# A change to a kernel

A Trainium2 kernel in raw Bass. Each change is traced through the code before it is run; then its result is given, and at the end why.

## The inputs

From the reference program:

~~~python
D_MODEL = 1024
BATCH = 1
SEQ = 128
DEPTH = 2
DEC_BATCH = 1
DEC_SEQ = 256
PAST_LEN = 128
GRID_W = 64
N_HEADS = 8
QK_NOPE = 64
QK_ROPE = 32
QK_DIM = QK_NOPE + QK_ROPE
V_DIM = 64
Q_LORA = 384
KV_LORA = 256
ROPE_THETA = 10000.0
Q_BLOCK = 128
LRU_WIDTH = 1024
LRU_BLOCKS = 8
LRU_BW = LRU_WIDTH // LRU_BLOCKS
CONV_W = 4
LRU_C = 8.0
FF_HIDDEN = -(-8 * D_MODEL // (3 * 256)) * 256
N_MOD = 6
EPS = 1e-6
OFF_KV = Q_LORA
OFF_KR = OFF_KV + KV_LORA
OFF_LX = OFF_KR + QK_ROPE
OFF_LG = OFF_LX + LRU_WIDTH
OFF_MG = OFF_LG + LRU_WIDTH
IN_COLS = OFF_MG + 2 * D_MODEL
kernel_name = "hybrid_mla_rglru_diffusion_step"
~~~

The reference program's inputs, by name, type and shape:

~~~text
x_prompt: float32 [1, 128, 1024]
x_sample: float32 [1, 256, 1024]
cache_ckv: float32 [1, 2, 128, 256]
cache_krope: float32 [1, 2, 128, 32]
state_lru_fwd: float32 [1, 2, 1024]
state_lru_bwd: float32 [1, 2, 1024]
c: float32 [1, 1024]
c_ctx: float32 [1024]
w_mod: float32 [2, 1024, 6144]
b_mod: float32 [2, 6144]
g_pre_mix: float32 [2, 1024]
g_post_mix: float32 [2, 1024]
g_pre_ffn: float32 [2, 1024]
g_post_ffn: float32 [2, 1024]
w_in: float32 [2, 1024, 4768]
g_q: float32 [2, 384]
w_q_up: float32 [2, 384, 768]
g_kv: float32 [2, 256]
w_kv_up: float32 [2, 256, 1024]
w_o_mla: float32 [2, 512, 1024]
conv_w: float32 [2, 4, 1024]
conv_b: float32 [2, 1024]
w_rg: float32 [2, 2, 8, 128, 128]
b_rg: float32 [2, 2, 1024]
w_ig: float32 [2, 2, 8, 128, 128]
b_ig: float32 [2, 2, 1024]
lru_lambda: float32 [2, 2, 1024]
w_o_lru: float32 [2, 1024, 1024]
w_out: float32 [2, 1024, 1024]
w_ffn_in: float32 [2, 1024, 5632]
w_ffn_out: float32 [2, 2816, 1024]
~~~

## The kernel

This version passes the check below. Parts that the changes do not touch are left out, as marked.

~~~python
from contextlib import ExitStack
import numpy as np
import concourse.bass as bass
from concourse import mybir
P = 128
D = 1024
DEPTH = 2
PAST = 128
HEADS = 8
NOPE, ROPE, VD = 64, 32, 64
QK = NOPE + ROPE
QL, KVL = 384, 256
LRU = 1024
FF = 2816
NMOD = 6
GRID_W = 64
EPS = 1e-6
TP, TS = 128, 256
T = TP + TS
TK = T + PAST
C = D // P
FC = FF // P
# ... lines 23 to 30 left out
F = mybir.dt.float32
FR = mybir.dt.float32r
ALU = mybir.AluOpType
ACT = mybir.ActivationFunctionType
AX = mybir.AxisListType
EXP_LN = "natural_log_exp_and_others"
GROUPS = ((0, slice(0, TP)), (1, slice(TP, T)))
# ... lines 38 to 47 left out
NA = sum(k for _, k in ROWS_A.values())
NB = sum(k for _, k in ROWS_B.values())
MODS = ((6, "qk", "st_qkv"), (7, "gg1", "small"), (8, "m2a", "outs"), (9, "m1a", "outs"), (4, "m1b", None), (5, "ol1", None))
SUMMED = (10, 0, 2)
LATE = (6, 8)
EARLY = 4
# ... lines 54 to 58 left out
TILES = (1, 2, 0)
FIRST_LOADS = ((0, 2, 0, 512), (0, 4, 512, 256), (2, 2, 0, 512), (4, 2, 0, 512), (4, 4, 512, 256), (6, 2, 0, 512),
# ... lines 61 to 66 left out
        self.job, self.kc, self.cols, self.split, self.parts = job, kc, cols, split, parts
def plan_loads():
    loads = []
    def mod(r, quarters):
# ... lines 71 to 73 left out
        if (job, i) in SUM_AT:
            r, k = SUM_AT[job, i]
            loads.append(Load(("sum", r), 1, 1024, False, [("rows", "w_mod", k, 1, r * 512, 1024, 0)]))
    def w(job, name, c0, cols=512, chunks=(2, 2, 2, 2), second=None, gates_after=None):
        k0 = 0
# ... lines 79 to 148 left out
        self.sem, self.known = sem, known
# ... lines 150 to 152 left out
    def step(self, *label, by=1, layer=None):
        self.count += by
        if label:
            self.also(*label, layer=layer)
        return self.sem, by
# ... lines 158 to 163 left out
def program(nc, A, plan):
    new_plan = {}
    with ExitStack() as ctx:
        def sb(name, shape, dt=F):
            return ctx.enter_context(nc.sbuf_tensor(name, shape, dt))
        def sem(name):
            return ctx.enter_context(nc.semaphore(name))
# ... lines 171 to 179 left out
        act_at = -(-nc.sbuf_base // 32) * 32
        sb("act", [P, 2 * C * T])
        hh = nc.alloc_sbuf_tensor_at("act_high", [P, C, T], FR, offset=act_at)
# ... lines 183 to 188 left out
        ident = sb("ident", [P, P])
# ... lines 190 to 199 left out
        par = sb("par", [P, NA + NB])
        mod = sb("mod", [P, NMOD * C, 2])
        scale1 = sb("scale1", [P, C, 2])
        scale2 = sb("scale2", [P, C, 2])
        ss = sb("sums", [P, 24])
# ... lines 205 to 207 left out
        def total(r, g):
            if r == 6:
                return late_sums[:, g, :]
            if r == EARLY:
                return early_sums[:, g, :]
            if (r, g) == (2, 1):
                return partials[:, :]
            flat, at = (qkv_flat, 0) if r >= 8 else (y_flat, 1024 * r)
            return flat[:, at + 1024 * g:at + 1024 * g + 1024]
        cs = sb("cs", [P, C, 32])
        partials = sb("mod_partial", [P, 1024])
        partial = [partials[:, 512 * i:512 * i + 512] for i in range(2)]
        fold = sb("mod_fold", [P, 2])
        lam = [sb(f"lam{i}", [P, 2 * C]) for i in range(6)]
        half_decay, ndecay = lam[4], lam[5]
        hst = sb("hst", [P, 2, C])
        epsc = sb("epsc", [P, 2])
        sq_all = sb("sq", [P, 4, T])
        sq = [sq_all[:, i, :] for i in range(4)]
        squares_out = [sq_all[:, :, :].rearrange("p c t -> p (c t)")[:, 512 * i:512 * i + 512] for i in range(3)]
        t = [sb(f"t{i}", [P, T]) for i in range(2)]
        rstd = sb("rstd", [P, T])
        latent_sq = [*(q[:, :] for q in sq), rstd[:, :]]
        negmax = sb("negmax", [P, 2])
        psums = sb("psums", [P, 2])
        prec = sb("prec", [P, 2])
        def region(name, at, shape, dt=F):
            return nc.alloc_sbuf_tensor_at(name, shape, dt, offset=arena_at + at)
        TB = T * 4
        hidh = region("hid_high", 0, [P, FC, T], FR)
        hidl = region("hid_low", FC * TB, [P, FC, T], FR)
# ... lines 239 to 270 left out
        gain_ffn = nc.alloc_sbuf_tensor_at("gain_ffn", [P, 2, D], F, offset=act_at + C * T * 4)
        ROWS = {which: [nc.alloc_sbuf_tensor_at(f"{name}_{which}", [P, 2, P], F, offset=at + 1024 * i)
                        for i, name in enumerate(("gain_bias", "gain_post", "gain_row"))]
# ... lines 274 to 280 stand in the diff
        late_sums = nc.alloc_sbuf_tensor_at("late_mod_sums", [P, 2, D], F, offset=act_at + 4096)
        gain_rows_out = nc.dram_tensor("gain_rows_out", [2 * DEPTH, 2, D], F, kind="Internal").ap()
        def qt(h):
# ... lines 284 to 288 left out
        ps = [ctx.enter_context(nc.psum_tensor(f"bank{i}", [P, 512], F)) for i in range(8)]
        tensor_done = steps("tensor_done")
        scalar_done = steps("scalar_done")
        vector_done = steps("vector_done")
# ... lines 293 to 296 left out
        cache_full = steps("cache_full")
        stored = steps("stored")
        gpsimd_done = steps("gpsimd_done")
        PE, AC, VE, GP = tensor_done, scalar_done, vector_done, gpsimd_done
        sync_passed = sem("sync_passed")
        start_load = sem("start_load")
        start_fold = sem("start_fold")
        start_const = sem("start_const")
        start_mod = [[sem(f"start_{name}{q}") for q in range(4)] for name in ("shift", "scale")]
        start_x = [sem(f"start_x{g}") for g in range(2)]
        start_pe = sem("start_pe")
        start_ac = sem("start_ac")
        start_gp = sem("start_gp")
        end_store = sem("end_store")
        def in_layer(l):
            def at(s, *label, prev=False):
                return s.sem, s.value(l - 1 if prev else l, *label)
            return at
        def last(l, s):
            return s.sem, s.count
# ... lines 317 to 352 left out
        def bank(job, b):
            return ps[4 * set_of[job] + b]
# ... lines 355 to 363 left out
        def runs(l, kind, r):
            if kind == "mod":
                return l == 0
            return r in GAINS["ffn"] or l + 1 < DEPTH
# ... lines 368 to 372 left out
            return [(r, k < 0) for r in jobs[k][1]]
        def first_rows(kind, q):
            return partials[:, 512 * (q % 2) + 256 * kind:512 * (q % 2) + 256 * kind + 256]
# ... lines 376 to 382 stand in the diff
        @block.sync
        def _(sp):
            sp.dma_start(cache_c[0:C, 0:P], A["c_ctx"].rearrange("(n p) -> n p", p=P)).then_inc(start_load, 16)
            sp.dma_start(cache_c[C:2 * C, 0:P], A["c"].rearrange("b (n p) -> (b n) p", p=P)).then_inc(start_load, 16)
            sp.dma_start(ident[:, :], A["ident"]).then_inc(start_load, 16)
            sp.dma_start(fold[:, :], A["fold"]).then_inc(start_fold, 16)
            sp.dma_start(x[:, 0, :], A["x_prompt"].rearrange("b t d -> (b t) d")).then_inc(start_x[0], 16)
            sp.dma_start(x[:, 1:3, :], A["x_sample"].rearrange("b (a p) d -> p (b a) d", p=P)).then_inc(start_x[1], 16)
            def first_mods(kind, q):
                c0 = D * kind + 256 * q
                sp.dma_start(first_mod[:, 2 * q + kind, :, :], A["w_mod"][0:1, :, c0:c0 + 256].rearrange("a (k p) n -> p (a k) n", p=P)
                             ).then_inc(start_mod[kind][q], 16)
            def constants_in():
                for buf, name in ((rot, "rot"), (rep, "rep"), (reprot, "reprot"), (cos, "cos"), (sin, "sin")):
                    sp.dma_start(buf[:, :], A[name]).then_inc(start_const, 16)
            for l in range(DEPTH):
# ... lines 399 to 401 left out
                def vector_rows(l):
                    if l > 0:
                        sp.wait_ge(*in_layer(l - 1)(PE, "par"))
                        sp.sem_inc(sync_passed, 1)
                    for dst, rows in ((rows_a, ROWS_A), (rows_b, ROWS_B)):
                        for name, (r0, k) in rows.items():
# ... lines 408 to 414 left out
                            sp.dma_start(dst[r0:r0 + k, :], src).then_inc(*rows_full.step(by=16))
                    rows_full.also("all", layer=l)
                def gain_inputs(which):
# ... lines 418 to 420 left out
                    bias = A["b_mod"][l:l + 1, 512 * r0:512 * r0 + D]
                    post = A["g_post_mix" if which == "mix" else "g_post_ffn"][l:l + 1, :]
# ... lines 423 to 428 left out
                def early_inputs():
                    sp.wait_ge(*at(VE, "y", "mix", 0, 1))
                    sp.sem_inc(sync_passed, 1)
                    bias = A["b_mod"][l + 1:l + 2, 512 * EARLY:512 * EARLY + D]
# ... lines 433 to 438 left out
                def early_rows():
# ... lines 440 to 442 left out
                    dst = gain_rows_out[s:s + 1, :, :].rearrange("s g (h b n) -> (s g) h b n", h=2, b=4)
# ... lines 444 to 447 left out
                def gain_rows(which):
# ... lines 449 to 451 left out
                    dst = gain_rows_out[s:s + 1, :, :].rearrange("s g (h b n) -> (s g) h b n", h=2, b=4)
# ... lines 453 to 492 left out
                for n, load in enumerate(LOADS):
# ... lines 494 to 534 left out
                    if l == 0 and n < len(FIRST_LOADS):
                        k0, kc, c0, cols = FIRST_LOADS[n]
                        parts = [("rows", "w_in", k0, kc, OFF_LX + c0, cols, 0)]
                    for part in parts:
                        if part[0] == "rows":
                            _, name, k0, kc, c0, cols, o = part
                            width = load.kc * load.cols // kc
                            dst = slot[:, 0:load.kc * load.cols].rearrange("p (k n) -> p k n", n=width)
# ... lines 543 to 545 left out
                        else:
                            _, name, d, n0, o = part
                            dst = slot[:, o:o + 256].rearrange("p (n e) -> p n e", e=P)
# ... lines 549 to 551 left out
            for a in TILES:
                for h in range(2):
                    half = slice(512 * h, 512 * h + 512)
                    sp.wait_ge(*in_layer(DEPTH - 1)(VE, "x", "ffn", a, h))
                    if a == 0:
                        dst = A["y_prompt"].rearrange("b t d -> (b t) d")[:, half]
                    else:
                        dst = A["y_sample"][0:1, P * (a - 1):P * a, half].rearrange("b p d -> (b p) d")
# ... lines 560 to 595 left out
        def _(pe):
# ... lines 597 to 610 left out
            for l in range(DEPTH):
# ... lines 612 to 614 left out
                def banks_free(job):
                    for (s, *label), prev in reads_before(job):
                        pe.wait_ge(*at(s, *label, prev=prev))
# ... lines 618 to 673 left out
                def mod_fold(r):
# ... lines 675 to 680 left out
                def row_sums(o, pairs):
                    last = 4 * len(pairs) - 1
                    for n, r in enumerate(pairs):
                        pe.wait_ge(*at(VE, "summed", r))
                        for i in range(2):
                            for g in range(2):
                                m = 4 * n + 2 * i + g
                                for b in range(4):
                                    ins = nc.tensor.matmul(o[32 * b:32 * b + 32, :], one_row[:, 31 - m:63 - m],
                                                           total(r, g)[:, 512 * i + P * b:512 * i + P * b + P], start=m == 0, stop=m == last,
                                                           skip_group_check=True)
                    return ins
                def early_sums_out():
                    pe.wait_ge(*at(VE, "summed", EARLY))
                    for i in range(2):
                        for g in range(2):
                            for b in range(4):
                                ins = nc.tensor.matmul(bank("fi5", i)[32 * b:32 * b + 32, T:512], one_row[:, 31 - g:63 - g],
                                                       total(EARLY, g)[:, 512 * i + P * b:512 * i + P * b + P], start=False, stop=g == 1,
                                                       skip_group_check=True)
                    ins.then_inc(*PE.step("early_sums"))
                def next_sums():
                    row_sums(bank("fo_b", 3)[:, 0:P], SUMMED[1:]).then_inc(*PE.step("next_sums"))
                def next_turned():
# ... lines 705 to 714 stand in the diff
                        pe.wait_ge(*at(VE, "partial", 5))
                        pe.wait_ge(*at(VE, "mix", 7))
                        for i, r in enumerate(GAINS[which]):
                            for b in range(4):
                                ins = nc.tensor.matmul(o[32 * b:32 * b + 32, P * i:P * i + P], rep[:, 0:32],
                                                       partial[PARTIAL[r]][:, P * b:P * b + P], start=True, stop=True,
                                                       skip_group_check=True)
                    else:
                        pe.wait_ge(*at(VE, "summed", 10))
                        for i, r in enumerate(GAINS[which]):
                            for g in range(2):
                                for b in range(4):
                                    ins = nc.tensor.matmul(o[32 * b:32 * b + 32, P * i:P * i + P], one_row[:, 31 - g:63 - g],
# ... lines 728 to 734 stand in the diff
                    def products(a, h, i):
                        n = loads[2 * i + h]
                        s = SIDX[n] % SPL
                        view = [w[:, :].rearrange("p (k n) -> p k n", n=512) for w in (wh[s], wl[s])]
                        toks = slice(P * a, P * a + P)
                        o = token_bank(job, a, h)[:, :]
                        for kk in range(2):
                            k = 2 * i + kk
                            nc.tensor.matmul(o, high[:, k, toks], view[0][:, kk, :], start=k == 0, stop=False)
                            nc.tensor.matmul(o, high[:, k, toks], view[1][:, kk, :], start=False, stop=False)
                            ins = nc.tensor.matmul(o, low[:, k, toks], view[0][:, kk, :], start=False, stop=k == 2 * pairs - 1)
                        return ins
                    for i in range(pairs - 2):
                        pe.wait_ge(*at(VE, "low", loads[2 * i]))
                        pe.wait_ge(*at(VE, ready, 2 * i + 1))
                        if i == 0:
                            for h in range(2):
                                pe.wait_ge(*at(VE, "low", loads[h]))
# ... lines 753 to 757 left out
                        else:
                            for h in range(2):
                                pe.wait_ge(*at(VE, "low", loads[2 * i + h]))
                                for a in TILES:
                                    ins = products(a, h, i)
                                ins.then_inc(*PE.step("used", loads[2 * i + h]))
                        if i in after:
                            after[i]()
                    for a in TILES:
                        for h in range(2):
                            for i in (pairs - 2, pairs - 1):
                                pe.wait_ge(*at(VE, ready, 2 * i + 1))
# ... lines 770 to 777 stand in the diff
                def turn_first(lp, pre, job):
                    atp = in_layer(lp)
                    for c in (0, 1):
                        turned(atp, pre, job, c, (1,), "turn_first", layer=lp)
                    for c in (0, 1):
                        turned(atp, pre, job, c, (2,), "turn_sample", layer=lp)
                    pe.wait_ge(*at(VE, "y", {"ffn": "mix", "mix": "ffn"}[pre], 0, 1))
                    for a in (1, 2):
# ... lines 786 to 793 stand in the diff
                        turned(atp, pre, job, c, (0,), "turned", layer=lp)
                    turn_next(lp, pre, job, 4)
                def turn_next(lp, pre, job, c):
                    atp = in_layer(lp)
                    pe.wait_ge(*atp(VE, "hfull", pre, c - (4 if c < 6 else 2)))
                    turned(atp, pre, job, c, TILES, "turned", layer=lp)
# ... lines 800 to 804 left out
                def first_product(kinds, q):
                    if q == 1:
                        pe.wait_ge(*at(AC, "moved", 6))
                    elif q > 1:
                        pe.wait_ge(*at(VE, "first", 1, q - 1))
                    for kind in kinds:
                        pe.wait_ge(start_mod[kind][q], 16)
                        o = first_sums(kind, q)
                        for k in range(C):
                            quad = slice(32 * (k % 4), 32 * (k % 4) + 32)
                            ins = nc.tensor.matmul(o[quad, :], cs[:, k, :], first_mod[:, 2 * q + kind, k, :], start=k < 4, stop=k >= 4,
# ... lines 816 to 832 stand in the diff
                    hooks = {16: lambda: first_product((0, 1), q + 1), 24: lambda: first_fold((0, 1), q + 1)} if q < 3 else {}
                    def product(o, weights, acts, c, last=False):
                        if count[0] in hooks:
                            hooks[count[0]]()
                        count[0] += 1
                        return nc.tensor.matmul(o[:, 0:T], weights, acts, start=last is None and c == 0, stop=bool(last))
                    for n, job, banks, base in ((FIRST_WIDE[q], "lx0", range(4), 0), (FIRST_PAIR[q // 2], "lx1", range(2), 0)):
                        s = n % SPL
                        k0, kc, _, cols = FIRST_LOADS[n]
                        high, low = ([w[:, 0:kc * cols].rearrange("p (k n) -> p k n", n=cols)] for w in (wh[s], wl[s]))
                        pe.wait_ge(*at(AC, "high", n))
                        for c in (2 * q, 2 * q + 1):
                            pe.wait_ge(*at(AC, "hh", "mix", c))
                            for g in banks:
                                product(bank(job, g), high[0][:, c - k0, P * g:P * g + P], hh[:, c, :], c, None)
                            pe.wait_ge(*at(VE, "low", n))
# ... lines 849 to 858 left out
                def first_rest():
                    for half, n in enumerate(FIRST_REST):
                        s = n % SPL
                        high, low = (w[:, :].rearrange("p (k n) -> p k n", n=256) for w in (wh[s], wl[s]))
# ... lines 863 to 879 left out
                if l == 0:
                    for a in range(3):
# ... lines 882 to 885 left out
                        for c in range(4):
                            turned(at, "mix", "fo", c, (a,), "turned" if a == 2 else f"turned{a}", layer=0)
                    pe.wait_ge(*at(rows_full, "all"))
                    nc.tensor.transpose(ps[0][:, 0:NA], rows_a[0:NA, :], ident[0:NA, 0:NA])
                    nc.tensor.transpose(ps[0][:, NA:NA + NB], rows_b[0:NB, :], ident[0:NB, 0:NB]).then_inc(*PE.step("par"))
                    first_fold((0,), 0)
                    def late_turned(c):
                        pe.wait_ge(*at(AC, "moved", (c - 4, c - 2)[c > 5]))
                        turned(at, "mix", "fo", c, range(3), "turned", layer=0)
                    late_turned(4)
# ... lines 896 to 903 stand in the diff
                    first_rest()
                else:
                    split_job("lx0", hh, hl, ready=(VE, "h", "mix"), ready_high=(AC, "hh", "mix"), between=turn_between(l, "mix", "fo", {3: (5,), 11: (6,), 15: (7,)}))
                    split_job("lx1", hh, hl)
                def gate_block(c):
# ... lines 909 to 911 left out
                    pe.wait_ge(*at(VE, "low", n))
                    banks_free(f"gate{c}")
# ... lines 914 to 933 left out
                def latent_norms():
                    banks_free("st_qkv")
                    pe.wait_ge(*at(VE, "latent_sum", "q"))
                    nc.tensor.matmul(bank("st_qkv", 0)[:, 0:T], ones[:, :], latent_sq[0], start=True, stop=True).then_inc(*PE.step())
                    pe.wait_ge(*at(VE, "latent_sum", "kv"))
# ... lines 939 to 944 stand in the diff
                    pe.wait_ge(start_const, 16 * 5)
                    mod_fold(7)
                    for k in range(KC):
                        nc.tensor.transpose(bank("small", 0)[:, k * P:k * P + P], cache_c[:, k * P:k * P + P], ident[:, :])
                    nc.tensor.transpose(bank("small", 1)[:, 0:P], cache_k[:, :, :].rearrange("p q r -> p (q r)"), ident[:, :]
# ... lines 950 to 1129 left out
                token_job("wo", hh, hl, "mix_low", {0: lambda: gain_sums("mix", "wo")} if l == 0 else {}, lambda: pe.wait_ge(*at(VE, "mix", 5)))
                turn_first(l, "ffn", "wo")
                for j in range(FC // 2):
                    split_job(f"fi{j}", hh, hl, ready=(VE, "h", "ffn") if j == 0 else None, ready_high=(AC, "hh", "ffn"),
                              between=turn_between(l, "ffn", "wo", {3: (5,), 11: (6,), 15: (7,)}) if j == 0 else None,
                              after={1: early_sums_out} if j == 5 and l + 1 < DEPTH else None)
                def output_sums():
# ... lines 1137 to 1144 stand in the diff
        def _(ac):
            ac.wait_ge(start_pe, 2)
            ac.wait_ge(start_gp, 7)
            nc.scalar.activation(cs[:, :, 0:2], ps[7][:, 0:2 * C].rearrange("p (g c) -> p c g", g=2), ACT.Silu
                                 ).then_inc(start_ac, 1)
            ac.sem_inc(AC.sem, 1)
            made = [0]
            used = [0, []]
            for l in range(DEPTH):
# ... lines 1154 to 1156 left out
                def highs(job, i, ahead=0, layer=l):
                    upto = layer * len(SPLIT) + SIDX[of_job(job)[i]] + ahead
                    while made[0] <= upto:
# ... lines 1160 to 1163 left out
                        ac.wait_ge(*atm(PE, "used", SPLIT[m - SPL], prev=m < SPL))
                        for high, w in pieces(LOADS[n], wh[m % SPL], raw[m % RAW]):
                            nc.scalar.activation(high, w, ACT.Copy).then_inc(*AC.step())
# ... lines 1167 to 1232 left out
                def inverse_root(which, src, n, dst=rstd):
# ... lines 1234 to 1236 left out
                    nc.scalar.activation(dst[:, :], dst[:, :], ACT.Exp, scale=-0.5).then_inc(*AC.step("rstd", which))
                def make_high(dst, src, label, *out):
                    ac.wait_ge(*label)
                    nc.scalar.activation(dst, src, ACT.Copy).then_inc(*AC.step(*out))
                def decay_power():
                    ac.wait_ge(*at(VE, "abslam"))
                    nc.scalar.activation(lam[0][:, :], lam[1][:, :], ACT.Exp, scale=-1.0).then_inc(*AC.step("explam"))
# ... lines 1244 to 1246 left out
                if l == 0:
# ... lines 1248 to 1253 left out
                    def move(chunks):
                        for c in chunks:
                            ac.wait_ge(*at(PE, "turned", "mix", c))
                            nc.scalar.activation(moved(c), turn_bank("fo", c)[:, 0:T], ACT.Copy).then_inc(*AC.step("moved", c))
# ... lines 1258 to 1263 stand in the diff
                        if q == 1:
# ... lines 1265 to 1273 stand in the diff
                else:
                    decay_power()
                    highs("lx1", 0)
                    decay_logarithm()
                highs("lx1", 3)
                def conv_centre(b):
                    for c in range(4 * b, 4 * b + 4):
                        ac.wait_ge(*at(PE, f"lx{b}", c % 4))
                        nc.scalar.activation(xc[:, c, :], bank(f"lx{b}", c % 4)[:, 0:T], ACT.Identity,
                                             scale=par_col("conv_w", 2 * C + c), bias=par_col("conv_b", c)
# ... lines 1284 to 1295 left out
                def lru_gates(b, after):
                    for j in range(4):
# ... lines 1298 to 1300 left out
                        for q in range(4):
                            ac.wait_ge(*at(PE, "gate", c, q))
                            dst = (r_ if q < 2 else i_)[:, q % 2, j, :]
                            nc.scalar.activation(dst, bank(f"gate{c}", q)[:, 0:T], ACT.Sigmoid,
                                                 bias=par_col("b_rg" if q < 2 else "b_ig", C * (q % 2) + c)
# ... lines 1306 to 1308 left out
                        for d in range(2):
                            nc.scalar.activation(tau[:, d, j, :], r_[:, d, j, :], ACT.Tanh,
                                                 scale=half_decay[:, C * d + c:C * d + c + 1]).then_inc(*AC.step())
# ... lines 1312 to 1481 left out
        def _(ve):
# ... lines 1483 to 1485 left out
            for l in range(DEPTH):
# ... lines 1487 to 1489 left out
                def own():
                    ve.wait_ge(*last(l, VE))
# ... lines 1492 to 1541 left out
                def mod_result(r):
# ... lines 1543 to 1545 left out
                    ve.wait_ge(*at(PE, "fold", r))
# ... lines 1547 to 1550 left out
                    rows = mod[:, 4 * r:4 * r + 4, :]
                    for g, o in enumerate(fold_tiles(r)):
                        nc.vector.tensor_reduce(rows[:, g, :], o.rearrange("p (q m) -> p m q", q=4)[:, 0:2, :], AX.X, ALU.add
                                                ).then_inc(*VE.step())
                    own()
                    bias = par[:, 4 * r:4 * r + 4].rearrange("p (g a) -> p g a", a=1).to_broadcast([P, 4, 2])
                    nc.vector.tensor_tensor(rows, rows, bias, ALU.add).then_inc(*VE.step("mod", r))
                def next_rows_out():
# ... lines 1559 to 1566 stand in the diff
                    nc.vector.tensor_tensor(mod[:, 4 * r:4 * r + 16, :].rearrange("p (r b) g -> p r b g", b=4), rows, bias, ALU.add
                                            ).then_inc(*VE.step())
                def next_mods():
                    ve.wait_ge(*at(PE, "next_turned"))
# ... lines 1571 to 1577 stand in the diff
                    ve.wait_ge(*at(PE, "gain_sums", which))
                    sums = bank(f"{job}_b", 2)[:, 0:2 * P].rearrange("p (h n) -> p h n", h=2)
                    nc.vector.tensor_tensor(row[:, :, :], sums, bias[:, :, :], ALU.add).then_inc(*VE.step())
                    own()
                    nc.vector.tensor_tensor(row[:, :, :], row[:, :, :], post[:, :, :], ALU.mult).then_inc(*VE.step("gain_rows", which))
                def early_rows():
                    bias, post, row = EARLY_ROWS
                    ve.wait_ge(*at(gain_full, "early_inputs"))
                    for i in range(2):
                        ve.wait_ge(*at(PE, "fi5", i))
                        nc.vector.tensor_tensor(row[:, i, :], bank("fi5", i)[:, T:512], bias[:, i, :], ALU.add).then_inc(*VE.step())
                    own()
                    nc.vector.tensor_tensor(row[:, :, :], row[:, :, :], post[:, :, :], ALU.mult).then_inc(*VE.step("early_rows"))
                def vec2(name):
                    return par_cols(name).rearrange("p (g a) -> p g a", a=1).to_broadcast([P, C, 2])
                def gain(dst, m, name, label, chunks=slice(0, C)):
                    own()
                    nc.vector.scalar_tensor_tensor(out=dst[:, chunks, :], in0=mod[:, m * C + chunks.start:m * C + chunks.stop, :], scalar=1.0,
                                                   in1=vec2(name)[:, chunks, :], op0=ALU.add, op1=ALU.mult).then_inc(*VE.step(*label))
                def shifted(pre, lp, job, dst_scale, shift, c, g):
                    toks = GROUPS[g][1]
                    src = moved(c) if (pre, lp) == ("mix", 0) else turn_bank(job, c)
                    nc.vector.tensor_scalar(t[c % 2][:, toks], src[:, toks], dst_scale[:, c, g:g + 1],
                                            mod[:, shift * C + c, g:g + 1], ALU.mult, ALU.add).then_inc(*VE.step())
                def normalise(pre, lp, job, next_job, dst_scale, shift, after, chunks=range(C), early=()):
                    atp = in_layer(lp)
                    def low(c):
# ... lines 1605 to 1634 left out
                def residual(job, post, pre, lp):
                    gains = GAIN[post]
                    def y(a, h):
                        half = slice(512 * h, 512 * h + 512)
                        ve.wait_ge(*at(AC, "ysq", post, a, h))
                        nc.vector.tensor_tensor(ytok[:, a, half], token_bank(job, a, h)[:, :], gains[:, min(a, 1), half], ALU.mult
                                                ).then_inc(*VE.step("y", post, a, h))
                    def add(a, h):
                        half = slice(512 * h, 512 * h + 512)
                        ve.wait_ge(*at(AC, "y_root", post, a))
                        ve.wait_ge(*at(VE, "y", post, a, h))
                        nc.vector.scalar_tensor_tensor(out=x[:, a, half], in0=ytok[:, a, half], scalar=ss[:, 18 + a:19 + a], in1=x[:, a, half],
                                                       op0=ALU.mult, op1=ALU.add).then_inc(*VE.step("x", post, a, h))
                    own()
                    ve.wait_ge(*at(gain_full, "spread", post))
                    for a in TILES:
                        if a == 0 and pre is not None:
                            scaled(pre, lp, 1)
                        y(a, 0)
# ... lines 1654 to 1661 stand in the diff
                        ve.wait_ge(*in_layer(lp)(AC, "first_half", pre))
                        nc.vector.tensor_scalar(ss[:, 15:16], ss[:, 6:7], 1.0 / D, EPS, ALU.mult, ALU.add
                                                ).then_inc(*VE.step("first_half", pre, layer=lp))
                def first_copy(kind, q):
                    ve.wait_ge(*at(PE, "first", kind, q))
                    nc.vector.tensor_copy(first_rows(kind, q), first_sums(kind, q)).then_inc(*VE.step("first", kind, q))
                def first_copies(q):
                    ve.wait_ge(*at(PE, "first", 1, q))
                    nc.vector.tensor_copy(partials[:, 512 * (q % 2):512 * (q % 2) + 512], ps[6][:, :]).then_inc(*VE.step("first", 0, q))
# ... lines 1671 to 1681 stand in the diff
                        shifted("mix", 0, "fo", scale1, 0, c, g)
                    VE.also("hfull", "mix", c)
                def first_low(c):
                    ve.wait_ge(*at(AC, "hh", "mix", c))
                    nc.vector.tensor_tensor(hl[:, c, :], t[c % 2][:, :], hh[:, c, :].bitcast(F), ALU.subtract
                                            ).then_inc(*VE.step("h", "mix", c))
                def decay_exponent():
                    nc.vector.tensor_scalar(lam[3][:, :], par_cols("lru_lambda"), -1.0, None, ALU.mult).then_inc(*VE.step())
                    own()
                    nc.vector.tensor_tensor(lam[1][:, :], lam[3][:, :], par_cols("lru_lambda"), ALU.max).then_inc(*VE.step("abslam"))
                def decay_sum():
                    ve.wait_ge(*at(AC, "explam"))
                    nc.vector.tensor_scalar(lam[2][:, :], lam[0][:, :], 1.0, None, ALU.add).then_inc(*VE.step("onelam"))
                def decay_result():
                    ve.wait_ge(*at(AC, "lnlam"))
                    own()
                    nc.vector.tensor_scalar(lam[2][:, :], lam[2][:, :], -1.0, TINY, ALU.add, ALU.add).then_inc(*VE.step())
                    nc.vector.tensor_scalar(lam[1][:, :], lam[1][:, :], TINY, None, ALU.add).then_inc(*VE.step())
# ... lines 1700 to 1705 left out
                    nc.vector.scalar_tensor_tensor(out=lam[3][:, :], in0=lam[3][:, :], scalar=0.0, in1=lam[0][:, :],
                                                   op0=ALU.max, op1=ALU.add).then_inc(*VE.step())
# ... lines 1708 to 1740 left out
                def xc_low(c):
                    ve.wait_ge(*at(AC, "xc_high", c))
                    nc.vector.tensor_tensor(xcl[:, c % 2, :], xc[:, c, :], xch[:, c % 2, :].bitcast(F), ALU.subtract
                                            ).then_inc(*VE.step("xc_low", c))
# ... lines 1745 to 1750 stand in the diff
                        for g, toks in GROUPS:
                            a, b = toks.start, toks.stop
                            dst = slice(a - min(off, 0), b - max(off, 0))
                            frm = slice(dst.start + off, dst.stop + off)
                            ve.wait_ge(VE.sem, VE.count - (1 if i else 0))
                            nc.vector.scalar_tensor_tensor(out=xc[:, c, dst], in0=lruh[:, c, frm], scalar=par_col("conv_w", tap * C + c),
                                                           in1=xc[:, c, dst], op0=ALU.mult, op1=ALU.add).then_inc(*VE.step())
                    VE.also("conv", c)
                def scans(c, j):
# ... lines 1760 to 1763 left out
                    for g, toks in GROUPS:
                        init = 0.0 if g == 0 else par_col("state_lru_fwd", c)
                        nc.vector.tensor_tensor_scan(tau[:, 0, j, toks], r_[:, 0, j, toks], i_[:, 0, j, toks], init,
                                                     ALU.mult, ALU.add).then_inc(*VE.step())
                    for g, toks in GROUPS:
                        init = 0.0 if g == 0 else par_col("state_lru_bwd", c)
                        nc.vector.tensor_tensor_scan(tau[:, 1, j, toks][:, ::-1], r_[:, 1, j, toks][:, ::-1],
                                                     i_[:, 1, j, toks][:, ::-1], init, ALU.mult, ALU.add).then_inc(*VE.step())
# ... lines 1772 to 1828 left out
                nc.vector.tensor_tensor(latent_sq[0], latent_sq[0], latent_sq[1], ALU.add).then_inc(*VE.step())
                nc.vector.tensor_tensor(latent_sq[QC], latent_sq[QC], latent_sq[QC + 1], ALU.add).then_inc(*VE.step("latent_sum", "kv"))
                own()
                nc.vector.tensor_tensor(latent_sq[0], latent_sq[0], latent_sq[2], ALU.add).then_inc(*VE.step("latent_sum", "q"))
# ... lines 1833 to 1839 left out
                gated(7)
                lows("m2a", 2)
                mod_partial(7)
# ... lines 1843 to 1848 stand in the diff
                input_scales(6)
                lows("m2b", 1)
                scans(5, 1)
                input_scales(7)
# ... lines 1853 to 1988 left out
                    nc.vector.tensor_tensor(ybuf[:, c, :], ybuf[:, c, :], t[c % 2][:, :], ALU.add).then_inc(*VE.step("mix", c))
# ... lines 1990 to 2003 left out
                def hid_low(c):
# ... lines 2005 to 2028 left out
                lows("fo", 10)
                gain_rows("ffn", "fo")
                if l + 1 < DEPTH:
                    next_rows_out()
                lows("fo", 15)
                if l + 1 < DEPTH:
                    next_mods()
# ... lines 2036 to 2042 stand in the diff
                    normalise("mix", l + 1, "fo", "lx0", scale1, 0, {1: 1, 3: 2, 5: 3}, early=(0, 1))
    return {n: s.labels for n, s in new_plan.items()}
_INS = ["x_prompt", "x_sample", "cache_ckv", "cache_krope", "state_lru_fwd", "state_lru_bwd", "c", "c_ctx", "w_mod", "b_mod",
        "g_pre_mix", "g_post_mix", "g_pre_ffn", "g_post_ffn", "w_in", "g_q", "w_q_up", "g_kv", "w_kv_up", "w_o_mla",
        "conv_w", "conv_b", "w_rg", "b_rg", "w_ig", "b_ig", "lru_lambda", "w_o_lru", "w_out", "w_ffn_in", "w_ffn_out"]
_OUTS = [("y_prompt", (1, TP, D)), ("y_sample", (1, TS, D)), ("new_ckv", (1, DEPTH, TP, KVL)),
         ("new_krope", (1, DEPTH, TP, ROPE)), ("new_lru_fwd", (1, DEPTH, LRU)), ("new_lru_bwd", (1, DEPTH, LRU))]
def constants():
# ... lines 2051 to 2062 left out
    return {"ident": np.eye(P, dtype=np.float32), "rot": np.kron(np.eye(k, dtype=np.float32), turn),
            "rep": np.tile(np.eye(ROPE, dtype=np.float32), (k, k)), "reprot": np.tile(turn, (k, k)),
            "fold": np.tile(np.eye(32, 2, dtype=np.float32), (P // 32, 1)), "cos": np.cos(ang).astype(np.float32), "sin": np.sin(ang).astype(np.float32)}
def tensors(nc, arrays):
    A = {n: nc.dram_tensor(f"in_{n}", a.shape, F, kind="ExternalInput").ap() for n, a in arrays.items()}
    A.update({n: nc.dram_tensor(f"out_{n}", shape, F, kind="ExternalOutput").ap() for n, shape in _OUTS})
# ... lines 2069 to 2080 left out
~~~

## The check

Each version is built for the chip and then run in the instruction-level simulator with its race detector on. The run must end, and the outputs must be finite and agree with the reference within bounds. A version can fail by a data race, a semaphore race, a deadlock, NaN or inf, wrong values, a read of memory that it has not written, or a refusal by the build. The simulator fills memory that was never written with NaN and refuses most reads of bytes that still belong to an earlier tile.

## Change 1, to the kernel above

~~~diff
--- before.py
+++ after.py
@@ -274,7 +274,7 @@
                 for which, at in (("mix", arena_at + keys_at), ("ffn", act_at))}
         GAIN = {"mix": gain_mix, "ffn": gain_ffn}
         next_rows = nc.alloc_sbuf_tensor_at("next_mod_rows", [P, P], F, offset=act_at + 3072)
-        late_rows = nc.alloc_sbuf_tensor_at("late_mod_rows", [P, P], F, offset=act_at + 3584)
+        late_rows = partials[:, 0:P]
         early_sums = region("early_mod_sums", 36 * TB, [P, 2, D])
         EARLY_ROWS = [region(f"early_{name}", 36 * TB + 8 * D + 1024 * i, [P, 2, P])
                       for i, name in enumerate(("gain_bias", "gain_post", "gain_row"))]
@@ -376,7 +376,7 @@
         def first_sums(kind, q):
             return ps[2 + kind][:, 0:256] if q == 0 else ps[6][:, 256 * kind:256 * kind + 256]
         def first_places(q):
-            return ps[1][:, 0:8] if q == 0 else ps[7][:, 0:8]
+            return ps[1] if q == 0 else ps[7]
         def moved(c):
             return qkv[:, c, :] if c < 6 else sq[c - 6]
         block = ctx.enter_context(nc.Block())
@@ -705,10 +705,10 @@
                     pe.wait_ge(*at(VE, "next_rows"))
                     nc.tensor.transpose(bank("fo_b", 3)[:, P:2 * P], next_rows[:, :], ident[:, :]).then_inc(*PE.step("next_turned"))
                 def late_sums_out():
-                    row_sums(bank("fo_b", 2)[:, T:512], LATE).then_inc(*PE.step("late_sums"))
+                    row_sums(bank("lx0", 3)[:, T:512], LATE).then_inc(*PE.step("late_sums"))
                 def late_rows_turned():
                     pe.wait_ge(*at(VE, "late_rows"))
-                    nc.tensor.transpose(bank("fo_b", 3)[:, T:512], late_rows[:, :], ident[:, :]).then_inc(*PE.step("late_turned"))
+                    nc.tensor.transpose(bank("st_qkv", 2)[:, 0:P], late_rows, ident[:, :]).then_inc(*PE.step("late_turned"))
                 def gain_sums(which, job):
                     o = bank(f"{job}_b", 2)
                     if which == "mix":
@@ -728,7 +728,7 @@
                                                            total(10, g)[:, 512 * i + P * b:512 * i + P * b + P], start=g == 0, stop=g == 1,
                                                            skip_group_check=True)
                     ins.then_inc(*PE.step("gain_sums", which))
-                def token_job(job, high, low, ready, after, begin_b, behind_first=None):
+                def token_job(job, high, low, ready, after, begin_b):
                     loads = of_job(job)
                     pairs = len(loads) // 2
                     banks_free(f"{job}_a")
@@ -770,8 +770,6 @@
                                 pe.wait_ge(*at(VE, "low", loads[2 * i + h]))
                                 ins = products(a, h, i)
                             ins.then_inc(*PE.step(job, a, h))
-                            if (a, h) == (TILES[0], 1) and behind_first is not None:
-                                behind_first()
                             if a == TILES[-1]:
                                 for i in (pairs - 2, pairs - 1):
                                     PE.also("used", loads[2 * i + h])
@@ -786,8 +784,10 @@
                         for c in (2, 3):
                             turned(atp, pre, job, c, (a,), f"turn{a}", layer=lp)
                     unread, acts = {"ffn": ("fi0", hh), "mix": ("lx0", hidh)}[pre]
-                    for i in range(10):
-                        nc.tensor.matmul(bank(unread, i % 4)[:, 0:T], acts[:, i % 2, 0:P], acts[:, 2 + i % 4, :], start=True, stop=True)
+                    if pre == "mix":
+                        late_sums_out()
+                    for i in range(10 if pre == "ffn" else 2):
+                        nc.tensor.matmul(bank(unread, i % 4 if pre == "ffn" else i % 3)[:, 0:T], acts[:, i % 2, 0:P], acts[:, 2 + i % 4, :], start=True, stop=True)
                     for c in range(4):
                         if c < 2:
                             pe.wait_ge(*atp(VE, "sample", pre, c))
@@ -816,17 +816,16 @@
                                                    skip_group_check=True)
                         ins.then_inc(*PE.step("first", kind, q))
                 def first_fold(kinds, q):
-                    pe.wait_ge(start_fold, 16)
                     if q == 1:
                         pe.wait_ge(*at(AC, "moved", 7))
                     elif q > 1:
                         pe.wait_ge(*at(VE, "added", 1, q - 1))
                     for kind in kinds:
                         pe.wait_ge(*at(VE, "first", kind, q))
-                        o = first_places(q)[:, 4 * kind:4 * kind + 4]
                         for g in range(2):
-                            ins = nc.tensor.matmul(o[:, 2 * g:2 * g + 2], first_rows(kind, q)[:, P * g:P * g + P], fold[:, :],
-                                                   start=kind == 0 and g == 0, stop=True, skip_group_check=True)
+                            at_col = 256 * kind + P * g
+                            ins = nc.tensor.transpose(first_places(q)[:, at_col:at_col + P], first_rows(kind, q)[:, P * g:P * g + P],
+                                                      ident[:, :])
                         ins.then_inc(*PE.step("first_fold", kind, q))
                 def first_piece(q):
                     count = [0]
@@ -896,8 +895,8 @@
                     late_turned(5)
                     first_product((1,), 0)
                     late_turned(6)
+                    first_fold((1,), 0)
                     late_turned(7)
-                    first_fold((1,), 0)
                     unread_products(6, ps[0])
                     for q in range(4):
                         first_piece(q)
@@ -939,6 +938,8 @@
                     nc.tensor.matmul(bank("st_qkv", 1)[:, 0:T], ones[:, :], latent_sq[QC], start=True, stop=True
                                      ).then_inc(*PE.step("latent_norms"))
                     mod_fold(6)
+                    if l > 0:
+                        late_rows_turned()
                 def keys():
                     banks_free("small")
                     pe.wait_ge(*at(cache_full, "all"))
@@ -1137,8 +1138,8 @@
                     gain_sums("ffn", "fo")
                     if l + 1 < DEPTH:
                         next_sums()
-                token_job("fo", hidh, hidl, "hid_low", {2: output_sums, **({4: next_turned, 8: late_sums_out} if l + 1 < DEPTH else {})},
-                          lambda: banks_free("fo_b"), late_rows_turned if l + 1 < DEPTH else None)
+                token_job("fo", hidh, hidl, "hid_low", {2: output_sums, **({4: next_turned} if l + 1 < DEPTH else {})},
+                          lambda: banks_free("fo_b"))
                 if l + 1 < DEPTH:
                     turn_first(l + 1, "mix", "fo")
         @block.scalar
@@ -1258,6 +1259,12 @@
                     def first_high(c):
                         ac.wait_ge(*at(VE, "hfull", "mix", c))
                         nc.scalar.activation(hh[:, c, :], t[c % 2][:, :], ACT.Copy).then_inc(*AC.step("hh", "mix", c))
+                    def direct_high(c):
+                        ac.wait_ge(*at(VE, "scale1", c // 2))
+                        for g, toks in GROUPS:
+                            ins = nc.scalar.activation(hh[:, c, toks], moved(c)[:, toks], ACT.Identity, scale=scale1[:, c, g:g + 1],
+                                                       bias=mod[:, c, g:g + 1])
+                            ins.then_inc(*AC.step(*(("hh", "mix", c) if g == 1 else ())))
                     move(range(6))
                     for q in range(4):
                         highs("lx0", 0, ahead=FIRST_WIDE[q])
@@ -1265,9 +1272,11 @@
                             decay_power()
                         elif q == 2:
                             decay_logarithm()
-                        first_high(2 * q)
                         if q == 0:
+                            direct_high(0)
                             move((6, 7))
+                        else:
+                            first_high(2 * q)
                         first_high(2 * q + 1)
                         if q % 2 == 0:
                             highs("lx0", 0, ahead=FIRST_PAIR[q // 2])
@@ -1559,8 +1568,9 @@
                     ve.wait_ge(*at(PE, "next_sums"))
                     nc.vector.tensor_copy(next_rows[:, :], bank("fo_b", 3)[:, 0:P]).then_inc(*VE.step("next_rows"))
                 def late_rows_out():
-                    ve.wait_ge(*at(PE, "late_sums"))
-                    nc.vector.tensor_copy(late_rows[:, :], bank("fo_b", 2)[:, T:512]).then_inc(*VE.step("late_rows"))
+                    ve.wait_ge(*at(PE, "late_sums", prev=True))
+                    ve.wait_ge(*at(PE, "lx0", 3))
+                    nc.vector.tensor_copy(late_rows, bank("lx0", 3)[:, T:512]).then_inc(*VE.step("late_rows"))
                 def turned_mods(turned, r):
                     rows = turned.rearrange("p (b m) -> p b m", b=4)[:, :, 0:8].rearrange("p b (r g) -> p r b g", g=2)
                     bias = par[:, 4 * r:4 * r + 16].rearrange("p (r b a) -> p r b a", b=4, a=1).to_broadcast([P, 4, 4, 2])
@@ -1571,7 +1581,7 @@
                     turned_mods(bank("fo_b", 3)[:, P:2 * P], 0)
                 def late_mods():
                     ve.wait_ge(*at(PE, "late_turned"))
-                    turned_mods(bank("fo_b", 3)[:, T:512], 6)
+                    turned_mods(bank("st_qkv", 2)[:, 0:P], 6)
                 def gain_rows(which, job):
                     bias, post, row = ROWS[which]
                     ve.wait_ge(*at(gain_full, "inputs", which))
@@ -1654,8 +1664,6 @@
                         if a == 0 and pre is not None:
                             scaled(pre, lp, 2)
                         y(a, 1)
-                        if (post, a) == ("ffn", TILES[0]) and pre is not None:
-                            late_mods()
                         add(a, 0)
                         add(a, 1)
                     if pre is not None:
@@ -1671,11 +1679,15 @@
                     VE.also("first", 1, q)
                 def first_add(kinds, q):
                     ve.wait_ge(*at(PE, "first_fold", kinds[-1], q))
-                    for kind in kinds:
-                        c = C * kind + 2 * q
-                        bias = par[:, c:c + 2].rearrange("p (g a) -> p g a", a=1).to_broadcast([P, 2, 2])
-                        o = first_places(q)[:, 4 * kind:4 * kind + 4].rearrange("p (g c) -> p g c", c=2)
-                        nc.vector.tensor_tensor(mod[:, c:c + 2, :], o, bias, ALU.add).then_inc(*VE.step("added", kind, q))
+                    n, k0 = len(kinds), kinds[0]
+                    sums = scale2[:, 2 * k0:2 * k0 + 2 * n, :]
+                    o = first_places(q)[:, 256 * k0:256 * k0 + 256 * n].rearrange("p (x q m) -> p x m q", x=2 * n, q=4)[:, :, 0:2, :]
+                    nc.vector.tensor_reduce(sums, o, AX.X, ALU.add).then_inc(*VE.step())
+                    own()
+                    bias = par[:, 0:2 * C].rearrange("p (k c a) -> p k c a", k=2, a=1)[:, k0:k0 + n, 2 * q:2 * q + 2, :]
+                    dst = mod[:, 0:2 * C, :].rearrange("p (k c) g -> p k c g", k=2)[:, k0:k0 + n, 2 * q:2 * q + 2, :]
+                    nc.vector.tensor_tensor(dst, sums.rearrange("p (k c) g -> p k c g", k=n), bias.to_broadcast([P, n, 2, 2]), ALU.add
+                                            ).then_inc(*VE.step("added", kinds[-1], q))
                 def first_shift(c):
                     ve.wait_ge(*at(AC, "moved", c))
                     for g in range(2):
@@ -1745,6 +1757,8 @@
                 def branch_inputs(b):
                     for k in range(4 * b, 4 * b + 4):
                         ve.wait_ge(*at(AC, "conv", k))
+                        if k == 3 and l > 0:
+                            late_rows_out()
                         nc.vector.tensor_copy(lruh[:, k, :], bank(f"lx{b}", k % 4)[:, 0:T]).then_inc(*VE.step("lx", k))
                 def convolve(c):
                     for i, (tap, off) in enumerate(((0, -2), (1, -1), (3, 1))):
@@ -1843,6 +1857,8 @@
                 input_scales(4)
                 lows("m2a", 3)
                 input_scales(5)
+                if l > 0:
+                    late_mods()
                 mod_result(6)
                 scans(4, 0)
                 lows("m2b", 0)
@@ -2036,7 +2052,6 @@
                     gain(scale1, 1, "g_pre_mix", ("scale1",))
                 lows("fo", -1)
                 if l + 1 < DEPTH:
-                    late_rows_out()
                     lows("lx0", 0, layer=l + 1)
                 residual("fo", "ffn", *(("mix", l + 1) if l + 1 < DEPTH else (None, None)))
                 if l + 1 < DEPTH:
~~~

### Trace

1. The hunks, in order.
- `late_rows` becomes `partials[:, 0:P]`, no longer its own 512 bytes at `act_at + 3584`.
- `first_places(q)` returns the whole bank 1 (q = 0) or bank 7.
- `late_sums_out` writes `bank("lx0", 3)[:, T:512]`; `late_rows_turned` writes `bank("st_qkv", 2)[:, 0:P]`.
- `token_job` loses `behind_first`.
- `turn_first` calls `late_sums_out` for "mix", with 2 filler matmuls instead of 10.
- `first_fold` becomes transposes against `ident`; the `start_fold` wait goes.
- `first_fold((1,), 0)` moves before `late_turned(7)`.
- `latent_norms` ends with `late_rows_turned()` when l > 0.
- The "fo" `token_job` drops hook 8.
- ScalarE gains `direct_high(0)` at q = 0.
- `late_rows_out` waits on `late_sums` (prev) and `lx0` 3, and is called in `branch_inputs` at k == 3. `late_mods` reads `st_qkv` 2 and moves after `input_scales(5)`.
- `first_add` reduces into `scale2`, then adds the bias.

2. Late sums on PE. T = 384, so `[:, T:512]` is 128 columns, matching `one_row[:, 31-m:63-m]` (32 outputs) by P. `row_sums` uses `start=m == 0` for each b, on 32-partition quadrants. A start clears the bits of the whole bank in those quadrants, columns 0:384 included. In `turn_first` the next writer of lx0 bank 3 was a filler, `i % 4`; now `i % 3` reaches 0 and 1 only. Data in 0:384 is not touched by clearing.

3. Does the later lx0 job disturb columns 384:512? The layer-1 `split_job("lx0")` writes `[:, 0:T]` by the pattern of `product`; its start clears bits over the bank, not data. The late-sums group has stopped by then, so its data stays. `late_rows_out` reads after `PE "lx0", 3`, so no engine writes that bank during the read unless a later job does.

4. Is lx0 bank 3 free when `late_sums_out` writes it? lx0 has one set of four banks. `turned(...)` for "fo" writes `turn_bank("fo", c)`, whose body is omitted. The fillers already wrote all four lx0 banks at this place, so the set must be free of readers here. The filler wrote bank 3 at i = 3 and 7 after the same waits, including `pe.wait_ge(*at(VE, "y", ..., 0, 1))`. The same point now holds the sums. Question: which l does `at` carry? `turn_first(l + 1, "mix", "fo")` runs inside iteration l = 0, so `at(VE, "summed", r)` is layer 0, as before. Its step `late_sums` is labelled layer 0; the reader in layer 1 uses `prev=True`, which gives layer 0. This closes.

5. The operands of the sums. LATE = (6, 8). `total(8, g)` is in `qkv_flat` at 0 to 2048, `total(6, g)` is `late_sums` at `act_at + 4096`, 8192 bytes. Moving the reads later needs both regions intact until the end of fo. `hh` is at `act_at`, [P, 8, 384] of 4 bytes, so chunk c is bytes 1536c to 1536c+1536. `late_sums` covers 4096 to 12288, chunks 2 to 7. `gain_ffn` is at `act_at + 12288`, hence outside it. Layer-1 `hh` writes need `hfull` from `normalise`, with `early=(0, 1)`. Chunks 0 and 1 cover 0 to 3072, which ends exactly where `next_rows` begins. Chunk 2 covers 3072 to 4608 and meets `late_sums` at 4096. ScalarE writes `hh` chunk 2 after `hfull` 2, which needs the PE's turned label of chunk 2, issued after `late_sums_out` in the same PE stream. The `turn_sample` and `turn{a}` pieces come earlier, but `hfull` needs the prompt tile, `turned(..., (0,), "turned")`, after the sums. A completed later PE step implies the earlier matmuls completed, as the Trainium skill's TensorE page states that MATMULs complete in program order. `hl` starts at 12288 and `gain_ffn` was its tenant; the old late reads leave it unaffected.

6. `qkv_flat` for r = 8: during fo, who writes it? `qkv` is also `moved(c)` in layer 0 only. Old reads were at hook 8 of fo, before its end. New reads are after fo's products, with residual in progress. `ytok` is written by VectorE `y("ffn", a, h)` during the residual, and PE waits for `y(...)` of the tile 0 before the sums: `pe.wait_ge(*at(VE, "y", {"ffn": "mix", "mix": "ffn"}[pre], 0, 1))`. If `ytok` overlaid `qkv`, the sums would read overwritten rows. Apart from r = 6, `EARLY` and (2, 1), the `total` helper places r < 8 in `y_flat` and r ≥ 8 in `qkv_flat`; the name `y_flat` hints at another buffer (`ybuf`). r = 0, 2 and 10 are consumed by `next_sums` at hook 2. Where `ytok` lies is left out, so the printed lines neither confirm nor deny an overlap with rows 8.

7. `late_rows = partials[:, 0:P]`. Other users: `first_rows` in layer 0, `partial[0]` via `mod_partial`, `total(2, 1)`. The layer-1 write happens at `branch_inputs(0)`, k = 3. `total(2, 1)` is read at `next_sums` in layer 0, already done. `runs(l, "mod", r)` returns `l == 0`, so layer-1 `mod_partial` does nothing; `SUMMED` and the sum kind run in layer 0 for r with l + 1 < DEPTH. GAINS "ffn" rows may sum in layer 1: total(10) and EARLY use `late_sums`-type buffers, with r = 2 not in ffn. `partials` is therefore idle between this write and the transpose, unless a layer-1 ffn row has its partial in it early; r = 10 and EARLY live elsewhere.

8. Rows to transpose. `late_rows_turned` waits on `at(VE, "late_rows")`, now in layer 1; `VE.step("late_rows")` is recorded in layer 1. Deadlock question: `branch_inputs(0)` precedes VectorE's `latent_sum`, and PE in `latent_norms` has already waited for `latent_sum`, so `late_rows` is met.

9. The bank `st_qkv` 2. `banks_free("st_qkv")` runs at the head of `latent_norms`, which uses banks 0 and 1. Bank 2 gets the transpose. `mod_fold(6)` in layer 0 only uses `fold_tiles(6)`. The next job in the same set must wait for the `late_mods` read. Set of st_qkv: MODS pairs mod 6 with "qk" over "st_qkv"; the job after in that set is covered by `reads_before`, an omitted table. `late_mods` sits exactly before `mod_result(6)`, whose reads of the same job's banks in layer 0 already had to be waited for. In layer 1 `mod_result(6)` does not run; whether the wait table then names a VectorE step after `late_mods` cannot be seen. `keys()` writes "small", another job, after its own `banks_free("small")`.

10. Mods use. `turned_mods(…, 6)` writes `mod[:, 24:40, :]`, shift and scale, indices 3 and 4, for the ffn norm of layer 1. It reads `par[:, 24:40]`, layer-1 par by then. `sums` are all stopped by then. The uses of `scale2` and the ffn shift come after the mix output, later than `late_mods`. A gain for scale2 after `late_mods` in layer 1 is needed: placed after `mod_result` 8 in layer 0, it follows position `input_scales(5)` or not. The nearby printed order is `mod_result(6)` after `late_mods`, and scale2 in layer 0 needs mod 4·8 = 32 to 39, hence rows 8 and 9, whose `mod_result` must precede it. Rows 8 belong to "m2a", after "qk" in MODS.

11. First folds. `first_rows(kind, q)[:, P*g:P*g+P]` is [128, 128]; its partitions are 32·quad plus m, where quadrants hold sums over k mod 4 and m runs over the 32 columns of `cs`. The transpose gives column position 32·quad + m, with the channel on the partition. `first_add` reads `(x q m)` with x = 2n, q = 4, giving m = 32, takes "p x m q", and slices `[:, :, 0:2, :]` on m. Reduction over q: correct. x runs over (kind, g), where g is the chunk 2q+g, giving `sums` [P, 2n, 2], i.e. (k c) by group. The destination is `mod[k, 2q+c, g]`. Matches. For kinds (0, 1), 256·2 = 512 columns, one bank. `scale2` slice 0:4 is inside 8 chunks.

12. `cs[:, :, 2:32]` must be initialised; the old fold multiplied those rows by zero and was NaN-sensitive, so it is defined. The reduce drops m ≥ 2.

13. Bank 1 at q = 0. For kind 0, `first_fold((0,), 0)` follows "par" in ps[0]. Columns 0:256 of ps[1]; kind 1 columns 256:512. `late_turned(c)` writes `turn_bank("fo", c)`. Before, ps[1] columns 0:8 were in use through the same calls, so a whole-bank turn into ps[1] would already have destroyed them. But the second fold now precedes `late_turned(7)`. Fold banks: fo has set at 0 or 4; chunks 0 to 3 with four banks. If turn banks are ps[4..7], `first_sums` at ps[2], ps[3] and places ps[1] are clear. Bank 7 at q = 1 waits for "moved" 7, and ps[6] for "moved" 6: this fits c 6 → ps[6], 7 → ps[7], confirming the set.

14. Bank 1 collision at q = 0: VectorE reads kind 0 of bank 1 for `("added", 0, 0)` while PE may write kind 1 into bank 1, same quadrants. Does PE wait? `first_fold((1,), 0)` waits `at(VE, "first", 1, 0)`. VectorE's order is omitted: `first_copy(0,0)`, `first_add((0,),0)`, `first_copy(1,0)` or otherwise. If `first_add((0,),0)` precedes `first_copy(1, 0)`, the wait covers it. The old code had the same shared bank 1 and would have collided otherwise. The old accumulation had two tensor_tensor reads; the order is unchanged by this diff.

15. Then lx0 product into ps[1]: `unread_products(6, ps[0])` and `first_piece(0)` write banks of lx0, set 0, i.e. `bank("lx0", 1)` = ps[1]. `first_piece` waits `AC "hh" 0`. Formerly `first_high(0)` waited `hfull` 0, which followed both `first_add`s since shift and scale of the chunk are needed. Now `direct_high(0)` waits `VE "scale1", c // 2` = 0, and scale1 needs kind 1's add, which comes after kind 0's. `own()` precedes the gain. ps[1] is then read.

16. `direct_high(0)` computes Identity(scale·moved + bias). Does the VectorE label `("scale1", 0)` exist? The old printed label was `("scale1",)` for layer 1; the layer-0 gain call in lines 1671 onward is omitted, `gain(..., label, chunks)`. Its `bias=mod[:, 0, g]` was written by `first_add`, before scale1 with `own()`. `moved(0)` is ScalarE's own earlier output, and `move(range(6))` came several activations before. Is a same-engine wait needed? The race detector might; the conventional `own()`-like wait for ScalarE is absent here, but at(VE, "scale1", 0) transitively follows: PE `late_turned(4)` waits `moved` 0 (c−4 = 0) and PE's kind-1 fold is after it, then VectorE, then scale1. Ordered.

17. `first_low(0)` on VectorE uses `t[0] - hh[0]`, waiting for hh 0; `t` comes from `shifted`, same affine in fp32 up to rounding: difference is the low half plus tiny rounding. Fine. WAR on `t[0]`: `first_high(0)` formerly read t; now nobody but VectorE. The `hh` 0 label is at g == 1; a step with no label for g = 0 is counted. The loop does `ins.then_inc` — it stands inside the `for` or after? In the diff, `ins.then_inc(...)` is indented at the same level as `ins =`, so both steps are counted.

18. `scale2` as scratch: written in layer 0 start, real gain later; the next q's reduce follows previous add on the same engine. For q+1, the reduce overwrites `sums` read by the previous add; intervening `own()` calls in gain order it. For kinds (0,) and (1,) at q = 0 the slices 0:2 and 2:4 are disjoint. `("added", 0, q)` is no longer labelled for q > 0: the printed waits use `("added", 1, q - 1)` and q = 0 keeps both. Bank 7 rewrite at q = 2 waits for added 1, q−1. Good.

19. `start_fold` wait is removed from `first_fold`; `mod_fold` reads `fold` later. Its first printed use, `mod_fold(7)`, stands after `start_const` ≥ 80, a different semaphore; the Trainium skill's DMA page says DMAs on one queue are not completion-ordered. The bodies of `mod_fold` (675 to 680) and earlier unprinted waits cannot be read. A wait removed from a passing kernel needs another holder of `fold` if a read of it is left. MODS starts with r = 6 in `latent_norms`, so `mod_fold(6)` is the first user. `mod_fold` is not in the diff. The printed lines show no other `start_fold` wait, though about six lines of `mod_fold` are hidden.

20. Weighing. Layout, labels and indices close. Open points are the hidden `start_fold` wait in `mod_fold`, `ytok` against `qkv_flat`, and the wait table for `st_qkv` 2. Riskiest is the later read of `total(8, g)` and `late_sums`, closed for the latter by the PE order before "turned" in step 5. No printed line shows a certain fault; the forecast leans to a pass, with a data race as the main alternative.

Verdict before the run: it passes the check (chance of passing: 58 in 100).

### Result

The version failed with a data race.

~~~text
RaceCondition: Single-core race (core 0)
READ(t0) without proper synchronization with prior op WRITE(t0) which is DVE instruction #15, but this READ is only synchronized with DVE instructions through #14.
Prior Instruction I-12190 : DVE TensorScalarPtr wait:S[scalar_done]>=17 out=[dt.float32@t0_set:[[384, 128], [1, 128]]] in=[dt.float32@qkv_set:[[2304, 128], [1, 128]], dt.float32@scale1_set:[[16, 128], [1, 1]], dt.float32@mod_set:[[96, 128], [1, 1]]] op0=AluOpType.mult reverse0=False op1=AluOpType.add reverse1=False apply_transpose=False is_tensor_scalar_addr=False is_scalar_tensor_tensor=False is_tensor_tensor_scan=False negate_second_output=False  update:S[vector_done]++1
Current Instruction I-12195 : DVE TensorTensor wait:S[scalar_done]>=25 out=[dt.float32r@act_low_50_set:[[3072, 128], [1, 384]]] in=[dt.float32@t0_set:[[384, 128], [1, 384]], dt.float32@act_high_49_set:[[3072, 128], [1, 384]]] op=AluOpType.subtract  update:S[vector_done]++1
~~~

## Trying a fix

The message names `first_low(0)`: the current VectorE subtraction reads `t0` and waits only for `scalar_done` 25. The prior VectorE instruction, #15, writes `t0` columns 0:128 in `shifted`; the read is synchronised only through #14. Formerly `first_high(0)` waited for `hfull` 0 before releasing "hh" 0, so that wait also covered the shift. `direct_high(0)`, called in its place, waits for "scale1" 0 and reads `moved(0)`, so "hh" 0 no longer implies `t0` is written. `first_low` must wait for `hfull` itself, which covers both groups and keeps `direct_high`. Other chunks still use `first_high`; the wait is harmless there. A related lost wait is `start_fold` in `first_fold`: no printed line now waits for `start_fold` before `mod_fold`, whose body likely reads `fold`. The wait belongs at that helper's head.

~~~diff
--- before.py
+++ after.py
@@ -673,4 +673,5 @@
                         ins.then_inc(*PE.step("used", n))
                 def mod_fold(r):
+                    pe.wait_ge(start_fold, 16)
                     if not runs(l, "mod", r):
                         return
@@ -1695,4 +1696,5 @@
                     VE.also("hfull", "mix", c)
                 def first_low(c):
+                    ve.wait_ge(*at(VE, "hfull", "mix", c))
                     ve.wait_ge(*at(AC, "hh", "mix", c))
                     nc.vector.tensor_tensor(hl[:, c, :], t[c % 2][:, :], hh[:, c, :].bitcast(F), ALU.subtract
~~~

The wait for `hfull` counts both `shifted` writes, and these precede the read in VectorE order, so it orders the read without a deadlock. The `start_fold` wait is met by one early load and never reset, and may be redundant. Neither edit changes a step count or any space. The remaining risk is a second fault behind the first: rows 8 in `qkv_flat` under the later sums, or the bank of `late_turned`. Chance of passing: 77 in 100.

The patched version passed the check.

The pass bears out the `hfull` wait in `first_low`: it cures the race, is redundant for chunks 1 to 7, and keeps the whole change. The `start_fold` wait in `mod_fold` is a guess at left-out lines. The message does not name `fold`, and no run tested that wait alone, so the pass does not show it was needed; it gives up at most some freedom to start early. The patched version was not run on a chip.

## Why change 1 failed

The Trainium skill's VectorE page gives the rule: neither program order nor DRAIN makes a same-engine read-after-write safe. Before the change, ScalarE's wait in `first_high` carried the order to VectorE's subtraction.

That page also measured that one intervening DVE op removed the stale read. The sample-half shift follows the reported write, but what separates that later write from the read is not printed. Harm on a chip is unclear.

The trace in hindsight. Step 17 went wrong. It stood on the faulty pair, "`first_low(0)` on VectorE uses `t[0] - hh[0]`, waiting for hh 0", and closed it as "Fine". It checked rounding and the write-after-read on `t[0]`, but not read-after-write. Step 15 had already quoted that the new wait is `VE "scale1"`. Putting that beside `first_high`, which waits for `hfull`, would have shown what was lost. The code's many `own()` calls show that VectorE waits on itself.

Step 19 took it that `mod_fold` reads `fold`. The name suggests it, but the body is left out and the one printed read was in `first_fold`, which the change turned into transposes. The step also called `mod_fold(7)` the first printed use, though `mod_fold(6)` is printed before it in `latent_norms`, as the step itself says a few sentences later. Steps 6 and 7 also misplace rows 10: `next_sums` takes only `SUMMED[1:]`, rows 0 and 2, while `gain_sums("ffn", "fo")` reads `total(10, g)`, which `total` places in `qkv_flat` and not in a buffer like `late_sums`. Neither slip bears on the race. The doubts left open in steps 6 and 9, about `ytok` and `st_qkv` bank 2, concern lines the repair leaves unchanged, and the patched version shows no fault there in the simulator.

To carry over. When a producer on another engine stops reading a buffer and takes its input elsewhere, list every later reader that relied on that producer's semaphore for order, readers on the writer's own engine included, and find the wait that now covers the write.
